# A change to a kernel

A Trainium2 kernel in raw Bass. Each change is traced through the code before it is run; then its result is given, and at the end why.

## The inputs

From the reference program:

~~~python
D_MODEL = 1024
BATCH = 1
SEQ = 1024
DEPTH = 2
GRID_W = 64
CTX_LEN = 256
Q_BLOCK = 128
ROPE_BASE = 10000.0
RMS_EPS = 1e-6
LN_EPS = 1e-5
MLA_HEADS = 8
MLA_Q_LORA = 384
MLA_KV_LORA = 256
MLA_NOPE = 64
MLA_ROPE = 32
MLA_V = 64
MLA_QK = MLA_NOPE + MLA_ROPE
MLA_SCALE = MLA_QK ** -0.5
HEAD_DIM = 64
GQA_HEADS = 8
GQA_KV_HEADS = 2
GQA_GROUP = GQA_HEADS // GQA_KV_HEADS
GQA_SCALE = HEAD_DIM ** -0.5
MIX_WIDTH = MLA_HEADS * MLA_V + GQA_HEADS * HEAD_DIM
IN_SPLITS = (MLA_Q_LORA,
             MLA_Q_LORA + MLA_KV_LORA,
             MLA_Q_LORA + MLA_KV_LORA + MLA_ROPE,
             MLA_Q_LORA + MLA_KV_LORA + MLA_ROPE + GQA_HEADS * HEAD_DIM,
             MLA_Q_LORA + MLA_KV_LORA + MLA_ROPE + (GQA_HEADS + GQA_KV_HEADS) * HEAD_DIM)
IN_COLS = MLA_Q_LORA + MLA_KV_LORA + MLA_ROPE + (GQA_HEADS + 2 * GQA_KV_HEADS) * HEAD_DIM
N_GROUPS = 4
EXPERTS_PER_GROUP = 8
N_EXPERTS = N_GROUPS * EXPERTS_PER_GROUP
TOP_K = 2
D_FF_EXPERT = 512
MOE_BLOCK = 128
def setup_inputs(seed: int = 0) -> dict:
    key = jax.random.key(seed)
    ks = jax.random.split(key, 26)
    f32 = jnp.float32
    L, D = DEPTH, D_MODEL
    def nrm(k, shape, scale):
        return jax.random.normal(k, shape, f32) * scale
    return {
        "x": nrm(ks[0], (BATCH, SEQ, D), 1.0),
        "c": nrm(ks[1], (BATCH, D), 1.0),
        "ctx": nrm(ks[2], (BATCH, CTX_LEN, D), 1.0),
        "c_ctx": nrm(ks[3], (D,), 1.0),
        "w_ada": nrm(ks[4], (L, D, 6 * D), D ** -0.5),
        "b_ada": nrm(ks[5], (L, 6 * D), 0.02),
        "w_in": nrm(ks[6], (L, D, IN_COLS), D ** -0.5),
        "g_q_a": 1.0 + nrm(ks[7], (L, MLA_Q_LORA), 0.02),
        "w_q_b": nrm(ks[8], (L, MLA_Q_LORA, MLA_HEADS * MLA_QK), MLA_Q_LORA ** -0.5),
        "g_kv_a": 1.0 + nrm(ks[9], (L, MLA_KV_LORA), 0.02),
        "w_kv_b": nrm(ks[10], (L, MLA_KV_LORA, MLA_HEADS * (MLA_NOPE + MLA_V)), MLA_KV_LORA ** -0.5),
        "g_gqa_q": 1.0 + nrm(ks[11], (L, HEAD_DIM), 0.02),
        "g_gqa_k": 1.0 + nrm(ks[12], (L, HEAD_DIM), 0.02),
        "w_o": nrm(ks[13], (L, MIX_WIDTH, D), MIX_WIDTH ** -0.5 * BETA),
        "ln1_g": 1.0 + nrm(ks[14], (L, D), 0.02),
        "ln1_b": nrm(ks[15], (L, D), 0.02),
        "w_router_grp": nrm(ks[16], (L, D, N_GROUPS), D ** -0.5),
        "b_router_grp": nrm(ks[17], (L, N_GROUPS), 0.01),
        "w_router_exp": nrm(ks[18], (L, D, N_EXPERTS), D ** -0.5),
        "b_router_exp": nrm(ks[19], (L, N_EXPERTS), 0.01),
        "w_gate": nrm(ks[20], (L, N_EXPERTS, D, D_FF_EXPERT), D ** -0.5),
        "w_up": nrm(ks[21], (L, N_EXPERTS, D, D_FF_EXPERT), D ** -0.5),
        "w_down": nrm(ks[22], (L, N_EXPERTS, D_FF_EXPERT, D), D_FF_EXPERT ** -0.5 * BETA),
        "ln2_g": 1.0 + nrm(ks[23], (L, D), 0.02),
        "ln2_b": nrm(ks[24], (L, D), 0.02),
    }
def setup_inputs(seed=0):
    import zlib
    import numpy as np
    out = dict(_drawn_inputs(seed))
    spreads = {}
    factors = {'ctx': 4.284,
     'g_q_a': 8.0,
     'g_kv_a': 8.0,
     'g_gqa_q': 8.0,
     'g_gqa_k': 8.0,
     'b_router_grp': 8.0,
     'b_router_exp': 6.266}
    for name, (base, spread) in spreads.items():
        noise = np.random.default_rng([zlib.crc32(name.encode()), seed]).standard_normal(out[name].shape)
        drawn = base * np.exp(spread * noise) if base else spread * noise
        out[name] = __import__('jax').numpy.asarray(drawn.astype(out[name].dtype))
    for name, factor in factors.items():
        out[name] = (out[name] * factor).astype(out[name].dtype)
    return out
~~~

## The kernel

This version passes the check below. Parts that the changes do not touch are left out, as marked.

~~~python
import numpy as np
import concourse.bass as bass
from concourse import mybir
from contextlib import ExitStack, contextmanager
F32 = mybir.dt.float32
I32 = mybir.dt.int32
F32R = mybir.dt.float32r
ALU = mybir.AluOpType
ACT = mybir.ActivationFunctionType
AX = mybir.AxisListType
P = 128
D = 1024
# ... lines 13 to 15 left out
KC = D // P
CT = CTX // P
LT = SEQ // P
NT = CT + LT
# ... lines 20 to 34 left out
NGRP, PER, NE, TOPK, FF = 4, 8, 32, 2, 512
# ... lines 36 to 39 left out
NB = n_blocks(NT)
# ... lines 41 to 43 left out
        self.eng, self.sem, self.base, self.n = eng, sem, 0, 0
# ... lines 45 to 63 left out
def modulation(nc, A, S):
    NW, BUF = 512, 3
    with ExitStack() as cx:
# ... lines 67 to 83 left out
        def _(sp):
            for layer in range(DEPTH):
                w = A["w_ada"][layer].rearrange("(p a) n -> p a n", a=KC)
                with sp.Fori(0, per) as i:
                    for u in range(BUF):
                        if layer:
                            sp.wait_ge(mm_done, (i + layer * per - 1) * BUF + u + 2)
                            sp.dma_start(wt[:, u], w[:, :, bass.ds((i * BUF + u) * NW, NW)]).then_inc(w_full[u], 16)
                        else:
                            sp.wait_ge(mm_done, i * BUF + 1)
                            sp.dma_start(wt[:, u], w[:, :, bass.ds((i * BUF + u) * NW, NW)]).then_inc(w_full[u], 16)
# ... lines 95 to 98 left out
        def _(act):
            act.dma_start(ccol[:, 0, :], A["c_ctx"].rearrange("(p a) -> p a", a=KC)).then_inc(small, 16)
            act.dma_start(ccol[:, 1, :], A["c"][0].rearrange("(p a) -> p a", a=KC)).then_inc(small, 16)
            act.dma_start(brow[:, :], A["b_ada"].rearrange("l n -> (l n)").partition_broadcast(2)).then_inc(small, 16)
            act.dma_start(S["x_s"][0:CTX, :], A["ctx"][0]).then_inc(copied, 16)
            act.dma_start(S["x_s"][CTX:CTX + SEQ, :], A["x"][0]).then_inc(copied, 16)
# ... lines 105 to 131 left out
def projections(nc, A, S, C, layer):
    last_layer = layer == DEPTH - 1
    ZW = Z_ALL // 3
    with ExitStack() as cx:
        new_semaphore = cx.enter_context(semaphores(nc))
        def sb(name, shape, dt=F32):
            return cx.enter_context(nc.sbuf_tensor(f"{name}{layer}", shape, dt))
        def sem(name, start=1):
            return new_semaphore(f"{name}{layer}", start)
# ... lines 141 to 148 left out
        hT = sb("hT", [P, KC, P])
# ... lines 150 to 175 left out
        w_loaded, x_loaded = sem("w_loaded"), sem("x_loaded")
        prep = sem("prep", 0)
        t_full, freed, hi_done = sem("t_full"), [sem("freed0"), sem("freed1")], sem("hi_done")
# ... lines 179 to 189 left out
        def _(sp):
            def load_x(t):
                sp.dma_start(xt[:, :], S["x_s"].rearrange("(t p) n -> t p n", p=P)[bass.ds(t, 1)]
                             .rearrange("a p n -> p (a n)")).then_inc(x_loaded, 16)
            def store(t, ends=0):
                for b in range(2):
                    sp.wait_ge(freed[b], 1 + 6 * t + 6 - ends + 1)
                for n in range(2):
                    sp.dma_start(S["q_mla"][bass.ds(t, 1), n].rearrange("a p h n -> p (a h) n"),
                                 qT[n][:, :, :].bitcast(F32)).then_inc(q_stored, 16)
                    sp.dma_start(S["k_mla"][n, :, :, bass.ds(t * P, P)], kT[n][:, :, :].bitcast(F32)).then_inc(q_stored, 16)
                sp.dma_start(S["q_gqa"][bass.ds(t, 1)].rearrange("a p h n -> p (a h) n"), gqT[:, :, :].bitcast(F32)).then_inc(q_stored, 16)
                sp.dma_start(S["k_gqa"][:, :, bass.ds(t * P, P)], gkT[:, :, :].bitcast(F32)).then_inc(q_stored, 16)
# ... lines 203 to 209 left out
            sp.dma_start(w_q[:, :, :], A["w_q_b"][layer].rearrange("(a p) n -> p a n", p=P)).then_inc(w_loaded, 16)
            sp.dma_start(w_kv[:, :, :], A["w_kv_b"][layer].rearrange("(a p) n -> p a n", p=P)).then_inc(w_loaded, 16)
# ... lines 212 to 221 left out
        def _(pool):
            with nc.allow_non_contiguous_dma(reason="a few thousand column entries"):
                for s in range(2):
                    for n, part in enumerate((0, 1)):
                        o = layer * 6 * D + part * D
                        pool.dma_start(mod[:, s, n, :], S["ada"][s, o:o + D].rearrange("(a p) -> p a", p=P)).then_inc(prep, 16)
                pool.dma_start(g_col[:, 0:3], A["g_q_a"][layer].rearrange("(a p) -> p a", p=P)).then_inc(prep, 16)
                pool.dma_start(g_col[:, 3:5], A["g_kv_a"][layer].rearrange("(a p) -> p a", p=P)).then_inc(prep, 16)
            pool.dma_start(r_a[:, 0, :], A["g_gqa_q"][layer].partition_broadcast(P)).then_inc(prep, 16)
            pool.dma_start(r_a[:, 1, :], A["g_gqa_k"][layer].partition_broadcast(P)).then_inc(prep, 16)
            if layer == 0:
                nc.gpsimd.memset(C["zeros"][:, :], 0.0).then_inc(pool_step, 1)
                pool.wait_ge(pool_step, 2)
                pool.dma_start(S["xb"].rearrange("(b p) n -> p b n", p=P),
                               C["zeros"][:, :].unsqueeze(1).to_broadcast([P, NBP + 3, D])).then_inc(C["xb_zeroed"], 16)
# ... lines 237 to 245 left out
        def _(act):
# ... lines 247 to 254 left out
            def part_a2(t):
                act.wait_ge(z_full, 3 * t + 2)
                nc.scalar.activation(z[:, 0:ZW], zp[:, 0, 0:ZW], ACT.Copy).then_inc(z_act, 1)
# ... lines 258 to 269 left out
            def part_b1(t, g):
                act.wait_ge(t_full, g + 4)
                act.wait_ge(up_full, 4 * t + 1)
                nc.scalar.activation(qaT[:, 0:3, :], tp[0][:, 0:3, :], ACT.Copy).then_inc(freed[0], 1)
                for n in range(2):
                    act.wait_ge(up_full, 4 * t + n + 2)
                    nc.scalar.activation(q_tok[:, 4 * n:4 * n + 4, :], up[:, n, 0:4 * QK].rearrange("p (h d) -> p h d", h=4),
                                         ACT.Copy, scale=MLA_SCALE).then_inc(up_act, 1)
# ... lines 278 to 281 left out
                nc.scalar.activation(v[:, 0:4 * VD].rearrange("p (h d) -> p h d", h=4),
                                     kv[:, :, NOPE:NOPE + VD], ACT.Copy).then_inc(up_act, 1)
                act.wait_ge(dve_step, PRE + A2 + 6 + t * (A2 + B1) + 1)
                nc.scalar.activation(gq2[:, :, 0, :], g_tok[:, 0:H_GQA, :], ACT.Copy)
                nc.scalar.activation(gk2[:, 0, :, :, :], g_tok[:, H_GQA:G_ALL, :].unsqueeze(2).to_broadcast([P, H_KV, 2, HD]),
                                     ACT.Copy).then_inc(g_hi, 1)
            def part_b2(t, g):
                act.wait_ge(q_stored, 16 * NST * t + 1)
                for n, dst in enumerate((kT, kT, qT, qT)):
                    act.wait_ge(t_full, g + 5 + n + 1)
                    h0 = 4 * (n % 2)
                    nc.scalar.activation(dst[0][:, h0:h0 + 4, :], tp[n % 2][0:QK, :, :], ACT.Copy).then_inc(hi_done, 1)
                act.wait_ge(t_full, g + 10)
                nc.scalar.activation(gqT[:, 0:4, :], tp[0][:, :, :], ACT.Copy).then_inc(freed[0], 1)
                act.wait_ge(t_full, g + 12)
                nc.scalar.activation(gkT[:, 0:2, :], tp[0][:, 0:2, :], ACT.Copy).then_inc(freed[0], 1)
            act.wait_ge(prep, 128)
            nc.scalar.activation(modt[:, 0:CT], mod[:, 0:1].to_broadcast([P, CT, 2, KC]), ACT.Copy)
            nc.scalar.activation(modt[:, CT:NT], mod[:, 1:2].to_broadcast([P, LT, 2, KC]), ACT.Copy).then_inc(modt_ready, 1)
# ... lines 301 to 312 left out
        def _(dve):
# ... lines 314 to 371 left out
            def part_b2(t, g):
                dve.wait_ge(q_stored, 16 * NST * t + 1)
                for n, dst in enumerate((kT, kT, qT, qT)):
                    h0 = 4 * (n % 2)
                    dve.wait_ge(hi_done, 4 * t + n + 2)
                    nc.vector.tensor_tensor(dst[1][:, h0:h0 + 4, :], tp[n % 2][0:QK, :, :],
                                            dst[0][:, h0:h0 + 4, :].bitcast(F32), ALU.subtract).then_inc(freed[n % 2], 1)
# ... lines 379 to 410 left out
        def _(pe):
            ident = C["ident"]
            def bank_free(b, n):
                pe.wait_ge(freed[b], n + 1)
            def part_x(t, taken):
                pe.wait_ge(x_loaded, 16 * (t + 1) + 1)
# ... lines 417 to 501 left out
def attention(nc, S, C, KV, layer, tiles, kb, name):
# ... lines 503 to 510 left out
    with ExitStack() as cx:
        new_semaphore = cx.enter_context(semaphores(nc))
        def sb(n, shape, dt=F32):
            return cx.enter_context(nc.sbuf_tensor(f"{n}_{name}{layer}", shape, dt))
        def sem(n, start=1):
            return new_semaphore(f"{n}_{name}{layer}", start)
# ... lines 517 to 596 left out
                    ins = nc.tensor.transpose(tp[:, k - lo, :], pr[:, n % 2, k * P:(k + 1) * P], C["ident"][:, :])
# ... lines 598 to 639 left out
        def _(act):
# ... lines 641 to 646 left out
            def spread(t, unit):
                act.wait_ge(r_full, UNITS * t + unit + 2)
                act.wait_ge(o_out, UNITS * t + unit + 1)
                nc.scalar.activation(rb[:, :], op[:, 1, :], ACT.Copy).then_inc(r_out, 1)
            with act.Fori(0, turns) as t:
                exponential(t, 0)
                for n in range(STEPS):
                    if NG == 3:
# ... lines 655 to 658 left out
                        nc.scalar.activation(pt[:, unit % 2, lo:hi, hh, a * P:(a + 1) * P], tp[:, 0:hi - lo, :],
                                             ACT.Copy).then_inc(t_act, 1)
# ... lines 661 to 667 left out
        def _(dve):
# ... lines 669 to 687 left out
                    ins = nc.vector.tensor_scalar(diag[:, i, :], C["ident"][:, :], rinv[:, i:i + 1], None, ALU.mult)
                ins.then_inc(diag_done, 1)
            def output(t, unit):
# ... lines 691 to 693 left out
                nc.vector.tensor_tensor(ot[:, :, :], op[:, 0, :].rearrange("p (a n) -> p a n", a=2),
                                        rb[:, :].rearrange("p (a n) -> p a n", a=2), ALU.mult).then_inc(o_out, 1)
# ... lines 696 to 720 left out
def norm_steps(nc, dve, ch, u, stats, mv, rs_wait, gain, bias, out, filler):
# ... lines 722 to 727 left out
    ch.link(nc.vector.tensor_tensor(u[:, :], u[:, :], gain, ALU.mult))
# ... lines 729 to 734 left out
def mix_and_route(nc, A, S, C, LG, layer, stream):
    first, end = (0, CT) if stream == 0 else (CT, NT)
    n_tiles = end - first
    NR = NGRP + NE
    name = f"{'ctx' if stream == 0 else 'lat'}{layer}"
    with ExitStack() as cx:
        new_semaphore = cx.enter_context(semaphores(nc))
        def sb(n, shape):
            return cx.enter_context(nc.sbuf_tensor(f"mr_{n}_{name}", shape, F32))
        def sem(n, start=1):
            return new_semaphore(f"mr_{n}_{name}", start)
        w_o = sb("w_o", [P, KC, D])
        w_r = sb("w_r", [P, KC, NR])
        b_r = sb("b_r", [P, NR])
        bc = sb("bc", [P, 5, D])
        ot = sb("ot", [P, KC, P])
        xt = sb("xt", [P, D])
        oT = sb("oT", [P, KC, P])
        u = sb("u", [P, D])
        x1 = sb("x1", [P, D])
        h = sb("h", [P, D])
        hT = sb("hT", [P, KC, P])
# ... lines 757 to 761 left out
        tp = [cx.enter_context(nc.psum_tensor(f"mr_tp{b}_{name}", [P, 4, P], F32)) for b in range(2)]
        mp = cx.enter_context(nc.psum_tensor(f"mr_mp_{name}", [P, D], F32))
        rp = cx.enter_context(nc.psum_tensor(f"mr_rp_{name}", [P, 512], F32))
        w_loaded, v_loaded, o_loaded, x_loaded = sem("w_loaded"), sem("v_loaded", 0), sem("o_loaded"), sem("x_loaded")
# ... lines 766 to 772 left out
        def row(ap, t):
            return ap.rearrange("(t p) n -> t p n", p=P)[bass.ds(t + first, 1)].rearrange("a p n -> p (a n)")
        @block.sync
        def _(sp):
            def load(t):
                sp.dma_start(ot[:, :, :], S["o_s"][bass.ds(t + first, 1)].rearrange("a p c n -> p (a c) n")).then_inc(o_loaded, 16)
            load(0)
            sp.dma_start(w_o[:, :, :], A["w_o"][layer].rearrange("(a p) n -> p a n", p=P)).then_inc(w_loaded, 16)
# ... lines 781 to 784 left out
        def _(pool):
            for n, part in enumerate((2, 3, 4)):
                c0 = layer * 6 * D + part * D
                pool.dma_start(bc[:, n, :], S["ada"][stream, c0:c0 + D].partition_broadcast(P)).then_inc(v_loaded, 16)
            pool.dma_start(bc[:, 3, :], A["ln1_g"][layer].partition_broadcast(P)).then_inc(v_loaded, 16)
            pool.dma_start(bc[:, 4, :], A["ln1_b"][layer].partition_broadcast(P)).then_inc(v_loaded, 16)
            pool.dma_start(w_r[:, :, 0:NGRP], A["w_router_grp"][layer].rearrange("(a p) n -> p a n", p=P)).then_inc(v_loaded, 16)
            pool.dma_start(w_r[:, :, NGRP:NR], A["w_router_exp"][layer].rearrange("(a p) n -> p a n", p=P)).then_inc(v_loaded, 16)
            pool.dma_start(b_r[:, 0:NGRP], A["b_router_grp"][layer].partition_broadcast(P)).then_inc(v_loaded, 16)
            pool.dma_start(b_r[:, NGRP:NR], A["b_router_exp"][layer].partition_broadcast(P)).then_inc(v_loaded, 16)
# ... lines 795 to 797 left out
        def _(act):
            def take_o(t):
                act.wait_ge(o_loaded, 16 * (t + 1) + 1)
                act.wait_ge(mix_full, 2 * t + 1)
                nc.scalar.activation(oT[:, :, :], ot[:, :, :], ACT.Copy).then_inc(o_taken, 1)
            def take_h(t):
                act.wait_ge(t_full, 2 * t + 2)
                nc.scalar.activation(hT[:, 0:4, :], tp[0][:, :, :], ACT.Copy).then_inc(t_act, 1)
            def load_x(t):
                act.dma_start(xt[:, :], row(S["x_s"], t)).then_inc(x_loaded, 16)
# ... lines 808 to 814 left out
            with act.Fori(1, n_tiles) as t:
# ... lines 816 to 819 left out
                take_h(t - 1)
            store(n_tiles - 1)
            take_h(n_tiles - 1)
            act.wait_ge(out_stored, 32 * n_tiles + 1)
        @block.tensor
        def _(pe):
            def groups(src, t_taken):
                for b in range(2):
                    pe.wait_ge(t_act if b == 0 else t_dve, t_taken + 1)
                    for k in range(4):
                        ins = nc.tensor.transpose(tp[b][:, k, :], src[:, bass.ts(4 * b + k, P)], C["ident"][:, :])
                    ins.then_inc(t_full, 1)
            def mix(t):
# ... lines 833 to 835 left out
                for n in range(2):
                    for k in range(KC):
                        ins = nc.tensor.matmul(mp[:, n * 512:(n + 1) * 512], oT[:, k, :], w_o[:, k, n * 512:(n + 1) * 512],
                                               start=(k == 0), stop=(k == KC - 1))
                    ins.then_inc(mix_full, 1)
            def route(t, taken):
# ... lines 842 to 845 left out
                for k in range(KC):
                    ins = nc.tensor.matmul(rp[:, 0:NR], hT[:, k, :], w_r[:, k, :], start=(k == 0), stop=(k == KC - 1))
# ... lines 848 to 857 left out
        def _(dve):
            ch = Chain(dve, steps)
            def take_h(t):
                dve.wait_ge(t_full, 2 * t + 3)
                nc.vector.tensor_copy(hT[:, 4:8, :], tp[1][:, :, :]).then_inc(t_dve, 1)
            def norm(t):
                ch.start(1 + STEPS * t)
                for n in range(2):
                    dve.wait_ge(mix_full, 2 * t + n + 2)
                    ch.step(nc.vector.tensor_tensor(u[:, n * 512:(n + 1) * 512], mp[:, n * 512:(n + 1) * 512],
                                                    bc[:, 0, n * 512:(n + 1) * 512], ALU.mult))
                dve.wait_ge(steps, ch.base + ch.n + 1)
                dve.wait_ge(x_loaded, 16 * (t + 1) + 1)
                ch.link(nc.vector.scalar_tensor_tensor(u[:, :], xt[:, :], ALPHA, u[:, :], ALU.mult, ALU.add))
# ... lines 872 to 879 left out
                ch.link(nc.vector.tensor_tensor(h[:, :], x1[:, :], bc[:, 2, :], ALU.mult))
                assert ch.n == STEPS - 1
                nc.vector.tensor_tensor(h[:, :], h[:, :], bc[:, 1, :], ALU.add).then_inc(h_ready, 1)
            def logits(t):
                dve.wait_ge(r_full, t + 2)
                ch.step(nc.vector.tensor_tensor(LG[:, bass.ds(t + first, 1), :].rearrange("p a n -> p (a n)"), rp[:, 0:NR],
# ... lines 886 to 889 left out
            with dve.Fori(1, n_tiles) as t:
                take_h(t - 1)
# ... lines 892 to 894 left out
            take_h(n_tiles - 1)
            ch.start(STEPS * n_tiles)
            logits(n_tiles - 1)
def routing(nc, S, C, R, layer):
# ... lines 899 to 902 left out
    with ExitStack() as cx:
        new_semaphore = cx.enter_context(semaphores(nc))
        def sb(n, shape, dt=F32):
            return cx.enter_context(nc.sbuf_tensor(f"rt_{n}{layer}", shape, dt))
        def sem(n, start=1):
            return new_semaphore(f"rt_{n}{layer}", start)
        T = {k: sb(f"t_{k}", list(C["dram"][k].shape)) for k in ("rev", "edges", "block_no", "upto")}
        h = sb("h", [P, nt, D])
# ... lines 911 to 923 left out
        cnt = sb("cnt", [P, nt, NE])
        big = sb("big", [P, NE * max(NE, nb + 1)])
        nbk = sb("nbk", [P, NE])
        endb = sb("endb", [P, NE])
        start = sb("start", [P, NE])
        total = sb("total", [P, NE])
        pos = sb("pos", [P, nt, NE])
        dest = sb("dest", [P, nt])
        blkf = sb("blkf", [P, nb + 2])
        pp = cx.enter_context(nc.psum_tensor(f"rt_pp{layer}", [P, 512], F32))
        tt = cx.enter_context(nc.psum_tensor(f"rt_tt{layer}", [P, 512], F32))
# ... lines 935 to 938 left out
        LG = R["lg"][:, t0:NT, :]
        @block.sync
        def _(sp):
            for k, tile in T.items():
                sp.dma_start(tile[(slice(None),) * len(tile.shape)], C["dram"][k]).then_inc(tables, 16)
# ... lines 944 to 951 left out
        def _(pe):
            pe.wait_ge(cnt_ready, 2)
            for j in range(nt):
                for i in range(j):
                    nc.tensor.matmul(pp[:, j * NE:(j + 1) * NE], C["ones"][:, :], cnt[:, i, :], start=(i == 0), stop=False)
                nc.tensor.matmul(pp[:, j * NE:(j + 1) * NE], C["tri"][:, :], cnt[:, j, :], start=(j == 0), stop=True)
            for i in range(nt):
                ins = nc.tensor.matmul(tt[:, 0:NE], C["ones"][:, :], cnt[:, i, :], start=(i == 0), stop=(i == nt - 1))
            ins.then_inc(prefix_done, 1)
        @block.vector
        def _(dve):
# ... lines 963 to 966 left out
            def first_equal(out, x, mx, rev, n):
                rr = r[:, :, 0:n]
                ch.link(V.tensor_tensor(rr, x, wide(mx, n), ALU.is_equal))
                ch.link(V.tensor_tensor(rr, rr, rev.unsqueeze(1).to_broadcast([P, nt, n]), ALU.mult))
# ... lines 971 to 973 left out
            le = LG[:, :, NGRP:NGRP + NE].rearrange("p t (g x) -> p t g x", g=NGRP)
            dve.wait_ge(tables, 65)
            ch.link(V.tensor_reduce(m[:, :], lg, AX.X, ALU.max))
            V.tensor_tensor(ex[:, :, :], lg, wide(m[:, :], NGRP), ALU.subtract).then_inc(shifted, 1)
            first_equal(ohg[:, :, :], lg, m[:, :], T["rev"][:, PER - NGRP:PER], NGRP)
            ch.link(V.tensor_tensor(sel[:, :, :, :], le, ohg[:, :, :].unsqueeze(3).to_broadcast([P, nt, NGRP, PER]), ALU.mult))
            ch.link(V.tensor_reduce(leg[:, :, :], sel[:, :, :, :].rearrange("p t g x -> p t x g"), AX.X, ALU.add))
            ch.link(V.tensor_reduce(m1[:, :], leg[:, :, :], AX.X, ALU.max))
            first_equal(oh[0][:, :, :], leg[:, :, :], m1[:, :], T["rev"][:, :], PER)
            ch.link(V.scalar_tensor_tensor(leg[:, :, :], oh[0][:, :, :], -BIG, leg[:, :, :], ALU.mult, ALU.add))
            ch.link(V.tensor_reduce(m2[:, :], leg[:, :, :], AX.X, ALU.max))
            V.tensor_tensor(e2[:, :], m2[:, :], m1[:, :], ALU.subtract).then_inc(shifted, 1)
            first_equal(oh[1][:, :, :], leg[:, :, :], m2[:, :], T["rev"][:, :], PER)
            for k in range(TOPK):
                ch.link(V.tensor_tensor(E[k][:, :, :, :], ohg[:, :, :].unsqueeze(3).to_broadcast([P, nt, NGRP, PER]),
                                        oh[k][:, :, :].unsqueeze(2).to_broadcast([P, nt, NGRP, PER]), ALU.mult))
            e_of = [e[:, :, :, :].rearrange("p t g x -> p t (g x)") for e in E]
            V.tensor_tensor(cnt[:, :, :], e_of[0], e_of[1], ALU.add).then_inc(cnt_ready, 1)
            dve.wait_ge(exps, 2)
            ch.link(V.tensor_reduce(q[:, :], ex[:, :, :], AX.X, ALU.add))
            ch.link(V.reciprocal(pstar[:, :], q[:, :]))
            dve.wait_ge(exps, 3)
            ch.link(V.tensor_scalar(q[:, :], e2[:, :], 1.0, None, ALU.add))
            ch.link(V.reciprocal(m[:, :], q[:, :]))
            ch.link(V.tensor_tensor(R["wt"][:, 0, 0:nt], m[:, :], pstar[:, :], ALU.mult))
            ch.link(V.tensor_tensor(R["wt"][:, 1, 0:nt], R["wt"][:, 0, 0:nt], e2[:, :], ALU.mult))
            dve.wait_ge(prefix_done, 2)
            ch.link(V.tensor_copy(total[:, :], tt[:, 0:NE]))
            b3 = big[:, 0:NE * MAXB].rearrange("p (e j) -> p e j", e=NE)
            ch.link(V.tensor_tensor(b3, total[:, :].unsqueeze(2).to_broadcast([P, NE, MAXB]),
                                    T["edges"][:, 0:MAXB].unsqueeze(1).to_broadcast([P, NE, MAXB]), ALU.is_gt))
            ch.link(V.tensor_reduce(nbk[:, :], b3, AX.X, ALU.add))
            b3 = big[:, 0:NE * NE].rearrange("p (e j) -> p e j", e=NE)
            ch.link(V.tensor_tensor(b3, nbk[:, :].unsqueeze(1).to_broadcast([P, NE, NE]), T["upto"][:, :, :], ALU.mult))
            ch.link(V.tensor_reduce(endb[:, :], b3, AX.X, ALU.add))
            ch.link(V.tensor_tensor(start[:, :], endb[:, :], nbk[:, :], ALU.subtract))
            ch.link(V.tensor_scalar(start[:, :], start[:, :], float(P), None, ALU.mult))
            ch.link(V.tensor_tensor(pos[:, :, :], pp[:, 0:nt * NE].rearrange("p (t e) -> p t e", e=NE),
                                    start[:, :].unsqueeze(1).to_broadcast([P, nt, NE]), ALU.add))
            for k in range(TOPK):
                ch.link(V.tensor_tensor(cnt[:, :, :], pos[:, :, :], e_of[k], ALU.mult))
                ch.link(V.tensor_reduce(dest[:, :], cnt[:, :, :], AX.X, ALU.add))
                V.tensor_copy(R["idx"][:, k, 0:nt], dest[:, :]).then_inc(idx_ready, 1)
            b3 = big[:, 0:NE * (nb + 1)].rearrange("p (b e) -> p b e", e=NE)
            ch.link(V.tensor_tensor(b3, endb[:, :].unsqueeze(1).to_broadcast([P, nb + 1, NE]),
                                    T["block_no"][:, 0:nb + 1].unsqueeze(2).to_broadcast([P, nb + 1, NE]), ALU.is_le))
            ch.link(V.tensor_reduce(blkf[:, 0:nb + 1], b3, AX.X, ALU.add))
            ch.link(V.tensor_scalar(blkf[:, 0:nb + 1], blkf[:, 0:nb + 1], float(NE - 1), None, ALU.min))
            ch.link(V.tensor_copy(R["blk"][:, 1:nb + 2], blkf[:, 0:nb + 1]))
            ch.link(V.tensor_copy(R["blk"][:, 0:1], endb[:, NE - 1:NE]))
        @block.gpsimd
        def _(pool):
            pool.wait_ge(h_loaded, 17)
            for k in range(TOPK):
                pool.wait_ge(idx_ready, k + 2)
                for t in range(nt):
                    pool.indirect_dma_start(S["xb"][:, :], bass.IndirectOffsetOnAxis(R["idx"][:, k, t:t + 1], 0),
                                            h[:, t, :], None, bounds_check=S["xb"].shape[0] - 1).then_inc(scattered, 16)
            pool.wait_ge(scattered, 16 * TOPK * nt)
def experts(nc, A, S, C, R, layer):
# ... lines 1034 to 1083 stand in the diff
            rows = S["xb"].rearrange("(b p) n -> b p n", p=P)
            for u in range(2):
                pool.dma_start(xb[:, u, :], rows[u]).then_inc(x_loaded[u], 16)
            pool.wait_ge(x_turned, 3)
            pool.dma_start(xb[:, 0, :], rows[2]).then_inc(x_loaded[0], 16)
            with pool.Fori(0, turns) as i:
# ... lines 1090 to 1097 stand in the diff
                        pool.wait_ge(y_stored, 16 * (b + 1))
                        pool.wait_ge(x_loaded[1 - u], 16 * (i + 2 + u))
# ... lines 1100 to 1184 stand in the diff
    nt = NT - t0
    with ExitStack() as cx:
        new_semaphore = cx.enter_context(semaphores(nc))
        def sb(n, shape):
            return cx.enter_context(nc.sbuf_tensor(f"cb_{n}{layer}", shape, F32))
        def sem(n, start=1):
            return new_semaphore(f"cb_{n}{layer}", start)
        y = [sb(f"y{k}", [P, nt, D]) for k in range(TOPK)]
        bc = sb("bc", [P, 4, D])
        xt = sb("xt", [P, D])
        u = sb("u", [P, D])
        x2 = sb("x2", [P, D])
        stats = sb("stats", [P, 2, 6])
        mv = sb("mv", [P, 2])
        veps = sb("veps", [P, 1])
        rstd = sb("rstd", [P, 1])
        filler = sb("filler", [P, 1])
        gathered, w_loaded, x_loaded = [sem(f"gathered{t}", 0) for t in range(nt)], sem("w_loaded"), sem("x_loaded")
        steps, mv_ready, eps_done, rstd_ready = sem("steps"), sem("mv_ready"), sem("eps_done"), sem("rstd_ready")
        x_used, x2_ready, out_stored = sem("x_used"), sem("x2_ready"), sem("out_stored")
        block = cx.enter_context(nc.Block())
        STEPS = 7
        @block.gpsimd
        def _(pool):
            for t in range(nt):
                for k in range(TOPK):
                    pool.indirect_dma_start(y[k][:, t, :], None, S["xb"][:, :],
                                            bass.IndirectOffsetOnAxis(R["idx"][:, k, t:t + 1], 0),
                                            bounds_check=S["xb"].shape[0] - 1).then_inc(gathered[t], 16)
            for t in range(nt):
                pool_rstd(nc, pool, C, mv, veps, rstd, mv_ready, eps_done, rstd_ready, t)
        @block.sync
        def _(sp):
            c0 = layer * 6 * D + 5 * D
            sp.dma_start(bc[:, 0, :], S["ada"][0, c0:c0 + D].partition_broadcast(P)).then_inc(w_loaded, 16)
            sp.dma_start(bc[:, 1, :], S["ada"][1, c0:c0 + D].partition_broadcast(P)).then_inc(w_loaded, 16)
            sp.dma_start(bc[:, 2, :], A["ln2_g"][layer].partition_broadcast(P)).then_inc(w_loaded, 16)
            sp.dma_start(bc[:, 3, :], A["ln2_b"][layer].partition_broadcast(P)).then_inc(w_loaded, 16)
            xs = S["x_s"].rearrange("(t p) n -> t p n", p=P)
            dst = (out[0] if last else S["x_s"]).rearrange("(t p) n -> t p n", p=P)
            with sp.Fori(0, nt) as t:
                sp.wait_ge(x_used, t + 1)
                sp.dma_start(xt[:, :], xs[bass.ds(t + t0, 1)].rearrange("a p n -> p (a n)")).then_inc(x_loaded, 16)
                sp.wait_ge(x2_ready, t + 2)
                sp.dma_start(dst[bass.ds(t, 1)].rearrange("a p n -> p (a n)"), x2[:, :]).then_inc(out_stored, 16)
            sp.wait_ge(out_stored, 16 * nt + 1)
        @block.vector
        def _(dve):
            ch = Chain(dve, steps)
            dve.wait_ge(w_loaded, 65)
            for gate, first, n in ((0, 0, CT), (1, CT, LT)):
                if last and gate == 0:
                    continue
                done = 0 if last else first
                for i in range(n):
                    t = i + done
                    dve.wait_ge(gathered[t], 16 * TOPK)
                    ch.start((i + done) * STEPS)
                    dve.wait_ge(x2_ready, t + 1)
                    w = [R["wt"][:, k, bass.ds(t, 1)] for k in range(TOPK)]
                    ya, yc = (y[k][:, bass.ds(t, 1), :].rearrange("p a n -> p (a n)") for k in range(TOPK))
                    ch.link(nc.vector.tensor_scalar(u[:, :], ya, w[0], None, ALU.mult))
                    ch.link(nc.vector.scalar_tensor_tensor(u[:, :], yc, w[1], u[:, :], ALU.mult, ALU.add))
                    ch.link(nc.vector.tensor_tensor(u[:, :], u[:, :], bc[:, gate, :], ALU.mult))
                    dve.wait_ge(x_loaded, 16 * (t + 1) + 1)
                    nc.vector.scalar_tensor_tensor(u[:, :], xt[:, :], ALPHA, u[:, :], ALU.mult, ALU.add).then_inc(x_used, 1)
# ... lines 1251 to 1259 left out
CONSTS = ("ident", "tri", "ones", "mhalf", "eps")
def backbone(nc, A, consts, out, stop=None):
    S = {}
    def dram(name, shape):
        S[name] = nc.dram_tensor(name, shape, F32, kind="Internal").ap()
    dram("x_s", [NT * P, D])
    dram("h_s", [NT * P, D])
    dram("o_s", [NT, P, KC, P])
    dram("ada", [2, DEPTH * 6 * D])
# ... lines 1269 to 1273 left out
    dram("xb", [(NBP + 3) * P, D])
    with ExitStack() as cx:
        C = {k: cx.enter_context(nc.sbuf_tensor(f"c_{k}", list(consts[k].shape), F32)) for k in CONSTS}
        C["dram"] = consts
        C["xb_zeroed"] = cx.enter_context(nc.semaphore("xb_zeroed"))
        R = {"lg": cx.enter_context(nc.sbuf_tensor("logits", [P, NT, NGRP + NE], F32)),
             "wt": cx.enter_context(nc.sbuf_tensor("weights", [P, TOPK, NT], F32)),
             "idx": cx.enter_context(nc.sbuf_tensor("slots", [P, TOPK, NT], I32)),
             "blk": cx.enter_context(nc.sbuf_tensor("blocks", [P, NB + 3], I32))}
        loaded = cx.enter_context(nc.semaphore("consts_loaded"))
        with nc.Block() as block:
            @block.sync
            def _(sp):
                for k in CONSTS:
                    n = len(consts[k].shape)
                    at = (slice(None),) * n
                    sp.dma_start(C[k][at], consts[k]).then_inc(loaded, 16)
                sp.wait_ge(loaded, 16 * len(CONSTS))
        modulation(nc, A, S)
        if stop == "ada":
            return S
        for layer in range(DEPTH):
            with nc.sbuf_tensor(f"zeros{layer}", [P, D if layer == 0 else 8], F32) as zeros:
                C["zeros"] = zeros
                projections(nc, A, S, C, layer)
            if stop == "proj":
                return S
            with ExitStack() as kx:
                new_semaphore = kx.enter_context(semaphores(nc))
                KV = {"k_mla": [kx.enter_context(nc.sbuf_tensor(f"k_mla{n}_{layer}", [QK, H_MLA, NT * P], F32R)) for n in range(2)],
                      "k_gqa": kx.enter_context(nc.sbuf_tensor(f"k_gqa{layer}", [P, 2 * H_KV, NT * P], F32R)),
                      "v": kx.enter_context(nc.sbuf_tensor(f"v_all{layer}", [P, NT, (H_MLA + H_KV) * VD], F32)),
                      "k_loaded": [new_semaphore(f"k_loaded{j}_{layer}") for j in range(H_MLA // 2 + 1)],
                      "v_loaded": new_semaphore(f"v_loaded{layer}"), "fresh": True}
# ... lines 1308 to 1313 left out
            if layer < DEPTH - 1:
                mix_and_route(nc, A, S, C, R["lg"], layer, 0)
            mix_and_route(nc, A, S, C, R["lg"], layer, 1)
            if stop == "mix":
                return S
            routing(nc, S, C, R, layer)
            if stop == "route":
                return S
            experts(nc, A, S, C, R, layer)
            combine(nc, A, S, C, R, layer, out)
# ... lines 1324 to 1326 left out
_INS = ["x", "c", "ctx", "c_ctx", "w_ada", "b_ada", "w_in", "g_q_a", "w_q_b", "g_kv_a", "w_kv_b", "g_gqa_q", "g_gqa_k",
        "w_o", "ln1_g", "ln1_b", "w_router_grp", "b_router_grp", "w_router_exp", "b_router_exp",
        "w_gate", "w_up", "w_down", "ln2_g", "ln2_b"]
def constants():
    f = np.float32
    i = np.arange(P)
    c = {"ident": np.eye(P, dtype=f), "tri": (i[:, None] < i[None, :]).astype(f), "ones": np.ones((P, P), f),
# ... lines 1334 to 1336 left out
    def all_rows(v):
        return np.ascontiguousarray(np.broadcast_to(np.asarray(v, f), (P,) + np.shape(v)))
# ... lines 1339 to 1341 left out
    e = np.arange(NE)
# ... lines 1343 to 1345 left out
    for name, dim in (("rope_mla", ROPE), ("rope_gqa", HD)):
        half = dim // 2
        inv = (f(ROPE_BASE) ** (-(np.arange(0, half, 2, dtype=f) / f(half)))).astype(f)
        ang = (rc[:, :, None] * inv).astype(f).astype(np.float64)
        cos, sin = np.cos(ang).astype(f), np.sin(ang).astype(f)
        t = np.zeros((NT, P, 2, 2, 2, half // 2), f)
# ... lines 1352 to 1358 left out
def kernel(**inputs):
# ... lines 1360 to 1362 left out
    arrays, A, consts = {}, {}, {}
    for name in _INS:
        a = np.ascontiguousarray(inputs[name])
        arrays[f"in_{name}"] = a
        A[name] = nc.dram_tensor(f"in_{name}", a.shape, mybir.dt.from_np(a.dtype), kind="ExternalInput").ap()
    for name, a in constants().items():
        arrays[f"const_{name}"] = a
        consts[name] = nc.dram_tensor(f"const_{name}", a.shape, F32, kind="ExternalInput").ap()
    out = nc.dram_tensor("out_0", (1, SEQ, D), F32, kind="ExternalOutput").ap()
    backbone(nc, A, consts, out)
    r = _run(nc, [arrays], core_ids=[0])
    return r.results[0]["out_0"]
~~~

## The check

Each version is built for the chip and then run in the instruction-level simulator with its race detector on. The run must end, and the outputs must be finite and agree with the reference within bounds. A version can fail by a data race, a semaphore race, a deadlock, NaN or inf, wrong values, a read of memory that it has not written, or a refusal by the build. The simulator fills memory that was never written with NaN and refuses most reads of bytes that still belong to an earlier tile.

## Change 1, to the kernel above

~~~diff
--- before.py
+++ after.py
@@ -1034,50 +1034,62 @@
     nb = n_blocks(NT if layer < DEPTH - 1 else LT)
     turns = (nb + 1) // 2
     FC = FF // P
+    PK = 4
+    LO0 = 5
     with ExitStack() as cx:
         new_semaphore = cx.enter_context(semaphores(nc))
-        def sb(n, shape):
-            return cx.enter_context(nc.sbuf_tensor(f"ex_{n}{layer}", shape, F32))
+        def sb(n, shape, dt=F32):
+            return cx.enter_context(nc.sbuf_tensor(f"ex_{n}{layer}", shape, dt))
         def sem(n, start=1):
             return new_semaphore(f"ex_{n}{layer}", start)
-        wg = sb("wg", [P, 2, KC, FF])
-        wu = sb("wu", [P, 2, KC, FF])
+        wr = sb("wr", [P, 2, 4, PK, FF])
+        wh = sb("wh", [P, 4, PK, FF], F32R)
+        wl = sb("wl", [P, 4, PK, FF], F32R)
         wd = sb("wd", [P, 2, FC, D])
         xb = sb("xb", [P, 2, D])
-        xT = sb("xT", [P, KC, P])
+        xh = sb("xh", [P, KC, P], F32R)
+        xl = sb("xl", [P, KC, P], F32R)
         sg = sb("sg", [P, FF])
         hm = sb("hm", [P, FF])
         hT = sb("hT", [P, FC, P])
         y = sb("y", [P, 2, D])
         tx = [cx.enter_context(nc.psum_tensor(f"ex_tx{b}_{layer}", [P, 4, P], F32)) for b in range(2)]
-        th = cx.enter_context(nc.psum_tensor(f"ex_th{layer}", [P, FC, P], F32))
+        th = [cx.enter_context(nc.psum_tensor(f"ex_th{b}_{layer}", [P, 4, P], F32)) for b in range(2)]
         gp = cx.enter_context(nc.psum_tensor(f"ex_gp{layer}", [P, FF], F32))
         vp = cx.enter_context(nc.psum_tensor(f"ex_vp{layer}", [P, FF], F32))
         yp = cx.enter_context(nc.psum_tensor(f"ex_yp{layer}", [P, D], F32))
-        g_loaded, u_loaded, d_loaded = ([sem(f"{n}_loaded{u}") for u in range(2)] for n in "gud")
+        raw_full = [[sem(f"raw_full{u}{p}") for p in range(4)] for u in range(2)]
+        d_loaded = [sem(f"d_loaded{u}") for u in range(2)]
         x_loaded = [sem(f"x_loaded{u}", 0) for u in range(2)]
-        x_turned, xT_act, xT_dve = sem("x_turned"), sem("xT_act"), sem("xT_dve")
-        g_full, u_full, y_full = ([sem(f"{n}_full{u}") for u in range(2)] for n in "guy")
+        hi_done, lo_done, piece_used = sem("hi_done"), sem("lo_done", LO0), sem("piece_used")
+        x_turned, xh_done, xl_done = sem("x_turned"), sem("xh_done"), sem("xl_done")
         silu_done, hm_ready, h_turned, hT_ready = sem("silu_done"), sem("hm_ready"), sem("h_turned"), sem("hT_ready")
-        y_act, y_dve, y_stored, y_left = sem("y_act"), sem("y_dve"), sem("y_stored", 0), sem("y_left", 2)
+        y_full, y_out, y_stored, y_left = sem("y_full"), sem("y_out", 2), sem("y_stored", 0), sem("y_left", 2)
         block = cx.enter_context(nc.Block())
         def filled(eng):
             return eng.value_load(R["blk"][0:1, 0:1], min_val=1, max_val=nb)
         @block.sync
         def _(sp):
+            def expert_of(b):
+                return sp.value_load(R["blk"][0:1, bass.ds(b + 1, 1)], min_val=0, max_val=NE - 1)
+            def piece(e, u, p):
+                w = A["w_gate" if p < 2 else "w_up"][layer][bass.ds(e, 1)].rearrange("e (a p) n -> p (e a) n", p=P)
+                sp.dma_start(wr[:, u, p], w[:, (p % 2) * PK:(p % 2 + 1) * PK, :]).then_inc(raw_full[u][p], 16)
             n = filled(sp)
+            e = expert_of(0)
+            for p in range(4):
+                piece(e, 0, p)
             with sp.Fori(0, turns) as i:
                 for u in range(2):
                     b = 2 * i + u
                     with sp.If(b < n):
-                        e = sp.value_load(R["blk"][0:1, bass.ds(b + 1, 1)], min_val=0, max_val=NE - 1)
-                        w = [A[k][layer][bass.ds(e, 1)].rearrange("e (a p) n -> p (e a) n", p=P) for k in ("w_gate", "w_up", "w_down")]
-                        sp.wait_ge(g_full[u], i + 1)
-                        sp.dma_start(wg[:, u], w[0]).then_inc(g_loaded[u], 16)
-                        sp.wait_ge(u_full[u], i + 1)
-                        sp.dma_start(wu[:, u], w[1]).then_inc(u_loaded[u], 16)
-                        sp.wait_ge(y_full[u], i + 1)
-                        sp.dma_start(wd[:, u], w[2]).then_inc(d_loaded[u], 16)
+                        e = expert_of(b)
+                        sp.wait_ge(y_full, 2 * b + 1)
+                        sp.dma_start(wd[:, u], A["w_down"][layer][bass.ds(e, 1)].rearrange("e (a p) n -> p (e a) n", p=P)).then_inc(d_loaded[u], 16)
+                        e = expert_of(b + 1)
+                        for p in range(4):
+                            sp.wait_ge(lo_done, 4 * b + p + LO0 - 3)
+                            piece(e, 1 - u, p)
         @block.gpsimd
         def _(pool):
             n = filled(pool)
@@ -1090,8 +1102,7 @@
                 for u in range(2):
                     b = 2 * i + u
                     with pool.If(b < n):
-                        pool.wait_ge(y_act, b + 2)
-                        pool.wait_ge(y_dve, b + 2)
+                        pool.wait_ge(y_out, 2 * b + 4)
                         pool.dma_start(rows[bass.ds(b, 1)].rearrange("a p n -> p (a n)"), y[:, u, :]).then_inc(y_stored, 16)
                         pool.wait_ge(x_turned, 2 * b + 5)
                         pool.dma_start(xb[:, 1 - u, :], rows[bass.ds(b + 3, 1)].rearrange("a p n -> p (a n)")).then_inc(x_loaded[1 - u], 16)
@@ -1100,85 +1111,118 @@
                         pool.sem_inc(y_left, 1)
         @block.tensor
         def _(pe):
-            def turn_x(u, loads, b):
-                pe.wait_ge(x_loaded[u], 16 * loads)
-                for k in range(2):
-                    pe.wait_ge(xT_act if k == 0 else xT_dve, b + 1)
-                    for c in range(4):
-                        ins = nc.tensor.transpose(tx[k][:, c, :], xb[:, u, bass.ts(4 * k + c, P)], C["ident"][:, :])
-                    ins.then_inc(x_turned, 1)
+            def turn_x(u, loads, k):
+                if k == 0:
+                    pe.wait_ge(x_loaded[u], 16 * loads)
+                for c in range(4):
+                    ins = nc.tensor.transpose(tx[k][:, c, :], xb[:, u, bass.ts(4 * k + c, P)], C["ident"][:, :])
+                ins.then_inc(x_turned, 1)
+            def turn_h(b, k):
+                pe.wait_ge(hm_ready, 2 * b + k + 2)
+                for c in range(2):
+                    ins = nc.tensor.transpose(th[k][:, c, :], hm[:, bass.ts(2 * k + c, P)], C["ident"][:, :])
+                ins.then_inc(h_turned, 1)
+            def product(out, b, p0):
+                for k in range(KC):
+                    p, j = p0 + k // PK, k % PK
+                    if j == 0:
+                        pe.wait_ge(lo_done, 4 * b + p + 1 + LO0)
+                    nc.tensor.matmul(out[:, :], xh[:, k, :], wh[:, p, j, :], start=(k == 0), stop=False)
+                    nc.tensor.matmul(out[:, :], xh[:, k, :], wl[:, p, j, :], start=False, stop=False)
+                    ins = nc.tensor.matmul(out[:, :], xl[:, k, :], wh[:, p, j, :], start=False, stop=(k == KC - 1))
+                    if j == PK - 1:
+                        ins.then_inc(piece_used, 1)
             n = filled(pe)
             turn_x(0, 1, 0)
+            turn_x(0, 1, 1)
             with pe.Fori(0, turns) as i:
                 for u in range(2):
                     b = 2 * i + u
                     with pe.If(b < n):
-                        pe.wait_ge(xT_act, b + 2)
-                        pe.wait_ge(xT_dve, b + 2)
-                        pe.wait_ge(g_loaded[u], 16 * (i + 1) + 1)
+                        pe.wait_ge(xl_done, 2 * b + 3)
                         pe.wait_ge(silu_done, b + 1)
-                        for k in range(KC):
-                            ins = nc.tensor.matmul(gp[:, :], xT[:, k, :], wg[:, u, k, :], start=(k == 0), stop=(k == KC - 1))
-                        ins.then_inc(g_full[u], 1)
-                        pe.wait_ge(u_loaded[u], 16 * (i + 1) + 1)
-                        pe.wait_ge(hm_ready, b + 1)
-                        for k in range(KC):
-                            ins = nc.tensor.matmul(vp[:, :], xT[:, k, :], wu[:, u, k, :], start=(k == 0), stop=(k == KC - 1))
-                        ins.then_inc(u_full[u], 1)
-                        turn_x(1 - u, i + 1 + u, b + 1)
-                        pe.wait_ge(hm_ready, b + 2)
-                        pe.wait_ge(hT_ready, b + 1)
-                        for c in range(FC):
-                            ins = nc.tensor.transpose(th[:, c, :], hm[:, bass.ts(c, P)], C["ident"][:, :])
-                        ins.then_inc(h_turned, 1)
-                        pe.wait_ge(hT_ready, b + 2)
+                        product(gp, b, 0)
+                        pe.wait_ge(hm_ready, 2 * b + 1)
+                        product(vp, b, 2)
+                        turn_x(1 - u, i + 1 + u, 0)
+                        turn_h(b, 0)
+                        turn_x(1 - u, i + 1 + u, 1)
+                        turn_h(b, 1)
                         pe.wait_ge(d_loaded[u], 16 * (i + 1) + 1)
-                        pe.wait_ge(y_act, b + 1)
-                        pe.wait_ge(y_dve, b + 1)
                         for m in range(2):
+                            pe.wait_ge(y_out, 2 * b + m + 1)
                             for c in range(FC):
+                                if m == 0 and c % 2 == 0:
+                                    pe.wait_ge(hT_ready, 2 * b + c // 2 + 2)
                                 ins = nc.tensor.matmul(yp[:, m * 512:(m + 1) * 512], hT[:, c, :], wd[:, u, c, m * 512:(m + 1) * 512],
                                                        start=(c == 0), stop=(c == FC - 1))
-                        ins.then_inc(y_full[u], 1)
+                            ins.then_inc(y_full, 1)
         @block.scalar
         def _(act):
-            def take_x(b):
-                act.wait_ge(x_turned, 2 * b + 2)
-                nc.scalar.activation(xT[:, 0:4, :], tx[0][:, :, :], ACT.Copy).then_inc(xT_act, 1)
+            def take_x(b, k):
+                act.wait_ge(x_turned, 2 * b + k + 2)
+                nc.scalar.activation(xh[:, 4 * k:4 * k + 4, :], tx[k][:, :, :], ACT.Copy).then_inc(xh_done, 1)
+            def high(u, loads, used, p):
+                act.wait_ge(raw_full[u][p], 16 * loads + 1)
+                if used is not None:
+                    act.wait_ge(piece_used, used + p)
+                nc.scalar.activation(wh[:, p], wr[:, u, p], ACT.Copy).then_inc(hi_done, 1)
+            def take_h(b, k):
+                act.wait_ge(h_turned, 2 * b + k + 2)
+                nc.scalar.activation(hT[:, 2 * k:2 * k + 2, :], th[k][:, 0:2, :], ACT.Copy).then_inc(hT_ready, 1)
             n = filled(act)
-            take_x(0)
+            take_x(0, 0)
+            take_x(0, 1)
+            for p in range(4):
+                high(0, 1, None, p)
             with act.Fori(0, turns) as i:
                 for u in range(2):
                     b = 2 * i + u
                     with act.If(b < n):
-                        act.wait_ge(g_full[u], i + 2)
-                        act.wait_ge(hm_ready, b + 1)
+                        high(1 - u, i + 1 + u, 4 * b + 2, 0)
+                        act.wait_ge(piece_used, 4 * b + 3)
+                        act.wait_ge(hm_ready, 2 * b + 1)
                         nc.scalar.activation(sg[:, :], gp[:, :], ACT.Silu).then_inc(silu_done, 1)
-                        take_x(b + 1)
-                        act.wait_ge(y_full[u], i + 2)
+                        high(1 - u, i + 1 + u, 4 * b + 2, 1)
+                        high(1 - u, i + 1 + u, 4 * b + 2, 2)
+                        take_x(b + 1, 0)
+                        take_h(b, 0)
+                        take_x(b + 1, 1)
+                        take_h(b, 1)
+                        high(1 - u, i + 1 + u, 4 * b + 2, 3)
                         act.wait_ge(y_left, b + 1)
-                        nc.scalar.activation(y[:, u, 0:512], yp[:, 0:512], ACT.Copy).then_inc(y_act, 1)
+                        for m in range(2):
+                            act.wait_ge(y_full, 2 * b + m + 2)
+                            nc.scalar.activation(y[:, u, m * 512:(m + 1) * 512], yp[:, m * 512:(m + 1) * 512], ACT.Copy).then_inc(y_out, 1)
         @block.vector
         def _(dve):
-            def take_x(b):
-                dve.wait_ge(x_turned, 2 * b + 3)
-                nc.vector.tensor_copy(xT[:, 4:8, :], tx[1][:, :, :]).then_inc(xT_dve, 1)
+            def rest_x(b, k):
+                dve.wait_ge(xh_done, 2 * b + k + 2)
+                nc.vector.tensor_tensor(xl[:, 4 * k:4 * k + 4, :], tx[k][:, :, :], xh[:, 4 * k:4 * k + 4, :].bitcast(F32),
+                                        ALU.subtract).then_inc(xl_done, 1)
+            def low(b, u, p):
+                dve.wait_ge(hi_done, 4 * b + p + 2)
+                nc.vector.tensor_tensor(wl[:, p], wr[:, u, p], wh[:, p].bitcast(F32), ALU.subtract).then_inc(lo_done, 1)
             n = filled(dve)
-            take_x(0)
+            rest_x(0, 0)
+            rest_x(0, 1)
+            for p in range(4):
+                low(0, 0, p)
             with dve.Fori(0, turns) as i:
                 for u in range(2):
                     b = 2 * i + u
                     with dve.If(b < n):
-                        dve.wait_ge(u_full[u], i + 2)
+                        low(b + 1, 1 - u, 0)
+                        low(b + 1, 1 - u, 1)
+                        dve.wait_ge(piece_used, 4 * b + 5)
                         dve.wait_ge(silu_done, b + 2)
-                        dve.wait_ge(h_turned, b + 1)
-                        nc.vector.tensor_tensor(hm[:, :], sg[:, :], vp[:, :], ALU.mult).then_inc(hm_ready, 1)
-                        take_x(b + 1)
-                        dve.wait_ge(h_turned, b + 2)
-                        nc.vector.tensor_copy(hT[:, :, :], th[:, :, :]).then_inc(hT_ready, 1)
-                        dve.wait_ge(y_full[u], i + 2)
-                        dve.wait_ge(y_left, b + 1)
-                        nc.vector.tensor_copy(y[:, u, 512:D], yp[:, 512:D]).then_inc(y_dve, 1)
+                        for k in range(2):
+                            half = slice(k * 2 * P, (k + 1) * 2 * P)
+                            nc.vector.tensor_tensor(hm[:, half], sg[:, half], vp[:, half], ALU.mult).then_inc(hm_ready, 1)
+                        rest_x(b + 1, 0)
+                        rest_x(b + 1, 1)
+                        low(b + 1, 1 - u, 2)
+                        low(b + 1, 1 - u, 3)
 def combine(nc, A, S, C, R, layer, out):
     last = layer == DEPTH - 1
     t0 = CT if last else 0
~~~

### Trace

1. Hunks in order. Allocation: `wg`/`wu` become `wr [P,2,4,4,512]` with `wh`, `wl` (F32R). `xT` becomes `xh`, `xl` (F32R). `th` becomes two PSUM tensors. New semaphores are `raw_full[u][p]`, `hi_done`, `lo_done` (start 5), `piece_used`, `xh_done`, `xl_done`, a single `y_full`, and `y_out` (start 2). SP: four weight pieces per block, prefetched one block ahead, with `expert_of(b + 1)`. Pool: one wait on `y_out`. PE: three-term products, split `turn_x`/`turn_h`, per-half `y_full`. ACT: `high`, `take_x`, `take_h`, all of y. DVE: `rest_x`, `low`, `hm` in halves.

2. Space. SBUF bytes per partition: wr 65536, wh 32768, wl 32768, wd 32768, xb 8192, xh 4096, xl 4096, sg, hm and hT 6144, y 8192, which totals 194560. Constants and R visible here add roughly 3 to 4 KB (ident, tri, ones 1536; lg 1440; wt and idx 160; blk small). That is about 198 KB against about 208 KiB usable per the Trainium skill's SBUF page, so more than 5 KiB remains. PSUM: tx 2, th 2, gp 1, vp 1, yp 2 = 8 banks, exactly the 8 that exist. Each matmul output is 512 fp32, one bank.

3. Index of the moved read. `expert_of(b + 1)` reads blk[b+2]. The last live b is n-1 ≤ nb-1, hence index nb+1. Routing writes `R["blk"][:, 1:nb + 2]`, indices 1..nb+1, capped at NE-1. Even the dead trip b=nb (odd nb) names nb+2, inside NB+3 columns.

4. SP against the raw slots. Does piece p of block b+1 overwrite slot 1-u too early? Its prior holder is block b-1. `low(b-1,p)` leaves lo_done at 5+4(b-1)+p+1 = 4b+p+2, and the wait is `4 * b + p + LO0 - 3` = 4b+p+2. For b=0 the waits are 2,3,4,5 against a start of 5, so all pass. ACT's read of the same piece is covered because `low` waited `hi_done`. Exact.

5. Load counts. u=0 at i reads slot 1 with i+1 loads (block 2i+1). u=1 reads slot 0 with i+2 loads (blocks 0,2,..,2i+2). `high(1 - u, i + 1 + u, ...)` waits 16*loads+1 with start 1. Each semaphore has one load in flight, since the next waits for the consumption of the previous. wd: `y_full` ≥ 2b+1 means blocks up to b-1 are finished, so block b-2's slot is free and d_loaded[u] is never doubly in flight.

6. High/low halves. `high` for block b+1, piece p, waits piece_used 4b+2+p. After block b's piece p it is 1+4b+p+1, equal. The increment sits on the third matmul of j=3, and the Trainium skill's TensorE page states that MATMULs complete in program order, so wh and wl of that piece are both finished. `low(b+1,p)` waits hi_done 4(b+1)+p+2, which only the matching `high` reaches, so wl's overwrite inherits the order. PE waits lo_done 4b+p+6; `low(b,p)` gives 5+4b+p+1. Equal.

7. x path. The initial transposes bring x_turned to 3; `take_x(0,k)` waits k+2. In block b, `take_x(b+1,k)` waits 2b+k+4 = 1+2(b+1)+k+1. That transpose follows both products on PE, so xh and xl of block b are no longer read. `rest_x(b+1,k)` waits xh_done 2b+k+4, the same count. Is tx[k] overwritten while read? PE waited `xl_done` 2b+3, meaning both rest_x(b) are done, and each followed its ACT copy. ACT and DVE therefore never share a tx bank; with k differing they are on separate banks. The dropped xT_act/xT_dve waits are replaced by this one.

8. Pool's x loads: `x_turned` 2b+5 still means both halves of block b+1 were transposed, so slot 1-u may be refilled with b+3. PE waits x_loaded only for k=0, and k=1 follows in its queue.

9. gp, vp, sg, hm. PE writes gp after silu_done b+1 (b silus) and vp after hm_ready 2b+1 (two per block, b blocks). Silu(b) waits piece_used 4b+3, gp complete, and hm_ready 2b+1, so sg is free. DVE waits 4b+5, vp complete, and silu b+2. The removed wait `h_turned` on hm: can hm(b) overwrite what `turn_h(b-1)` still reads? Piece_used 4b+5 comes from a matmul behind those transposes on PE, and completion is in order. That holds it.

10. th and hT. `turn_h(b,k)` waits hm_ready 2b+k+2, one per half. th[k] was read by take_h(b-1,k). PE's y loop of b-1 waited hT_ready 2(b-1)+2 and 2(b-1)+3 = 2b+1, all b blocks, so both reads are over. take_h(b,k) writes hT after h_turned of block b, behind the previous y matmuls. In the m=0 loop c=0 waits 2b+2 and c=2 waits 2b+3; m=1 inherits them. Transposes cover hm columns 0..255 and 256..511, and hT chunks 0,1 and 2,3.

11. y. y_out starts at 2; half m of block b-1 leaves 2b+m+1, and PE waits exactly that before rewriting bank m. So PE in one yp bank and ACT in the other never meet. ACT waits y_full 2b+m+2. Pool waits 2b+4, both halves copied. `y_left` keeps its start 2 and counting; the sole writer of y is now ACT, which waits it.

12. Cycle search, block b. SP needs y(b-1), then lo_done(b-1,·), both past. ACT runs high0, silu, high1, high2; high2 needs PE through piece 2, which needs hm(b-1) and lo(b,2), finished in the prior trip. PE then runs turn_x0; turn_h0 needs hm(b), where DVE needs hi(b+1,0..1) and silu. ACT has issued these before take_x. High3 needs piece 3, already used. DVE's low 2,3 follow, PE's y needs take_h, wd and ACT's copies of y(b-1), then ACT copies. For b=n-1 SP still loads block n's pieces, so high and low are fed. No cycle appears; the first trip starts from `high(0, 1, None, p)` after piece(e,0,p).

13. Legality and values. `rest_x` and the hm product have one PSUM input each; `low` has two SBUF inputs, both starting at partition 0. Matmul operands are F32R on both sides, made by ACT or DVE writes as in `projections`. start is set only on the first of 24 matmuls, stop on the last. hi·hi + hi·lo + lo·hi omits only lo·lo, a tiny term. Silu and Copy keep their roles. Each semaphore has one incrementing source. The register cost of additional `value_load`s on SP depends on the builder; nothing printed settles it.

14. Weighing: every count matches the buffer it protects, at b=0, mid-loop and the last block. The riskiest new access is the refill of `wr` slot 1-u, closed by the `lo_done` wait in step 4; next is hm's overwrite, closed by piece_used 4b+5. Residual doubt is precision and builder registers. The forecast is that the version passes.

Verdict before the run: it passes the check (chance of passing: 86 in 100).

### Result

The version failed with a semaphore race.

~~~text
SemaphoreRace: Activation (I-6558) waits for semaphore $117 ex_x_turned0 >= 2, which can be met by SP (I-5995) (incremented it to 1), PE (I-6300) (incremented it to 2) and also by PE (I-6300) (incremented it to 2), PE (I-6304) (incremented it to 3): on hardware the wait may pass after either.
~~~

## Trying a fix

ACT's `take_x(0, 0)` waits for `x_turned` >= 2. The run counted SP's start increment (to 1) and PE I-6300 (to 2). PE I-6304 (to 3) was uncounted: if SP's start came late, the two PE increments alone would meet the wait. I-6304 follows neither the wait nor SP's increment. Before its first transposes PE waits only for `x_loaded`, which starts at 0 and is filled by Pool. The change removed `pe.wait_ge(xT_act if k == 0 else xT_dve, b + 1)`, whose first pass waited for SP's start. Waiting for `x_turned` alone would leave `xh_done` and `xl_done` open to the same slip; `xl_done` is created last of the three, and SP likely raises the starts in creation order. Later chains pass through SP's weight loads.

~~~diff
--- before.py
+++ after.py
@@ -1134,4 +1134,5 @@
                         ins.then_inc(piece_used, 1)
             n = filled(pe)
+            pe.wait_ge(xl_done, 1)
             turn_x(0, 1, 0)
             turn_x(0, 1, 1)
~~~

PE's first `x_turned` increment now follows SP's start of `xl_done`, and with it the likely earlier starts of `x_turned` and `xh_done`. DVE raises `xl_done` only after these transposes, so the new wait cannot race or deadlock. No count or space changes. What remains is the left-out order of the starts, and a second fault in the high and low split that this stop hid; both weigh less than the direct match with the message. Chance of passing: 85 in 100.

The patched version passed the check.

The pass confirms that one wait on PE before its first transposes cures the fault for the check (not run on a chip). That SP raises starts in creation order was a guess at left-out lines. "`xh_done` and `xl_done` open" is half false: `xl_done` would not be open, because DVE's third raise of it follows PE's wait for 3. "only after these transposes" is false too: the first raise needs only the first half. PE gives up starting before SP's starts; `xh_done` at 1 should also serve.

## Why change 1 failed

The message rests on this rule: an increment that a wait did not count, but that could stand in for one it counted, is safe only when ordered after the wait or after the increments it counted. Before the change, the wait on `xT_act`, created after `x_turned`, supplied that order before the first half, if SP raises the starts in creation order. A late start only lowers the count and delays the wait, so the race alone would not corrupt data on a chip (not run).

On a chip. Only the checker objects to this; by the code and the pages no harm to the result on a chip follows (not run).

The trace in hindsight. Step 7 went wrong. It said "The dropped xT_act/xT_dve waits are replaced by this one", meaning `xl_done` at `2 * b + 3`. That wait stands inside `pe.Fori`, after `turn_x(0, 1, 0)` and `turn_x(0, 1, 1)`, so it replaces nothing for the initial pair. The step protected the data in `tx` and never asked what else the removed waits ordered.

At b=0 they waited for 1, a value that needs no consumer. That number, beside `def sem(n, start=1)` and `x_loaded` created with start 0, showed that the start value met the old wait and that the new prologue had none. The patched version puts such a wait back.

Step 13's "Each semaphore has one incrementing source" is also false: `x_turned` has its start increment from SP beside PE's. Step 12 followed the first trip for cycles only. The counts recomputed in steps 2 to 6 and 9 to 11 hold.

To carry over. When a change removes a wait that was already met by a semaphore's start value, check that each increment which another engine's wait does not count is still ordered after that wait, or after the start and the other increments that it counts; otherwise the increment may stand in for one that the wait counts. A wait on some other started semaphore, if its start value alone meets the wait, gives this order only if that start comes after the one that is counted.
